# A change to a kernel

A Trainium2 kernel in raw Bass. Each change is traced through the code before it is run; then its result is given, and at the end why.

## The inputs

From the reference program:

~~~python
D_MODEL = 1024
BATCH = 1
SEQ = 512
DEPTH = 2
DEC_BATCH = 8
DEC_SEQ = 1
PAST_LEN = 1024
PAGE_SIZE = 128
N_HEADS = 8
N_KV = 2
HEAD_DIM = 64
GROUP = N_HEADS // N_KV
WINDOW = 128
BLOCK = WINDOW
GLA_HEADS = 4
GLA_DK = 64
GLA_DV = 128
GATE_RANK = 16
GATE_TAU = 16.0
CHUNK = 16
D_FF = 2816
N_EXPERTS = 8
TOP_K = 2
D_FF_EXPERT = 1408
N_DENSE = (DEPTH + 1) // 2
N_MOE = DEPTH // 2
EPS = 1e-6
Q_W = N_HEADS * HEAD_DIM
KV_W = N_KV * HEAD_DIM
GK_W = GLA_HEADS * GLA_DK
GV_W = GLA_HEADS * GLA_DV
PROJ_W = Q_W + 2 * KV_W + 2 * GK_W + 2 * GV_W + GATE_RANK + 2 * D_MODEL
kernel_name = 'hybrid_swa_gla_adaln_decode_step'
_drawn_inputs = setup_inputs
def setup_inputs(seed: int = 0) -> dict:
    key = jax.random.key(seed)
    ks = jax.random.split(key, 32)
    f32 = jnp.float32
    def nrm(k, shape, scale):
        return jax.random.normal(k, shape, f32) * scale
    cw = min(WINDOW, PAST_LEN)
    D = D_MODEL
    return {
        'x_prompt': nrm(ks[0], (BATCH, SEQ, D), 1.0),
        'x_sample': nrm(ks[1], (DEC_BATCH, DEC_SEQ, D), 1.0),
        'cache_k': nrm(ks[2], (DEPTH, DEC_BATCH, cw, N_KV, HEAD_DIM), 1.0),
        'cache_v': nrm(ks[3], (DEPTH, DEC_BATCH, cw, N_KV, HEAD_DIM), 1.0),
        'state_gla': nrm(ks[4], (DEPTH, DEC_BATCH, GLA_HEADS, GLA_DK, GLA_DV), 4.0),
        'c_prompt': nrm(ks[5], (BATCH, D), 1.0),
        'c_sample': nrm(ks[6], (DEC_BATCH, D), 1.0),
        'ada_w': nrm(ks[7], (DEPTH, D, 6 * D), 0.5 * D ** -0.5),
        'ada_b': nrm(ks[8], (DEPTH, 6 * D), 0.02),
        'norm1_g': 1.0 + nrm(ks[9], (DEPTH, D), 0.05),
        'norm2_g': 1.0 + nrm(ks[10], (DEPTH, D), 0.05),
        'w_in': nrm(ks[11], (DEPTH, D, PROJ_W), D ** -0.5),
        'q_norm_g': 1.0 + nrm(ks[12], (DEPTH, HEAD_DIM), 0.05),
        'k_norm_g': 1.0 + nrm(ks[13], (DEPTH, HEAD_DIM), 0.05),
        'attn_sinks': nrm(ks[14], (DEPTH, N_HEADS), 1.0),
        'gla_wa2': nrm(ks[15], (DEPTH, GATE_RANK, GK_W), GATE_RANK ** -0.5),
        'gla_ba': nrm(ks[16], (DEPTH, GK_W), 0.1),
        'gla_norm_g': 1.0 + nrm(ks[17], (DEPTH, GLA_DV), 0.05),
        'w_branch_a': nrm(ks[18], (DEPTH, Q_W, D), Q_W ** -0.5),
        'w_branch_b': nrm(ks[19], (DEPTH, GV_W, D), GV_W ** -0.5),
        'w_out': nrm(ks[20], (DEPTH, D, D), D ** -0.5),
        'ffn_w_gate': nrm(ks[21], (N_DENSE, D, D_FF), D ** -0.5),
        'ffn_w_up': nrm(ks[22], (N_DENSE, D, D_FF), D ** -0.5),
        'ffn_w_down': nrm(ks[23], (N_DENSE, D_FF, D), D_FF ** -0.5),
        'router_w': nrm(ks[24], (N_MOE, D, N_EXPERTS), D ** -0.5),
        'router_b': nrm(ks[25], (N_MOE, N_EXPERTS), 0.01),
        'moe_w_gate': nrm(ks[26], (N_MOE, N_EXPERTS, D, D_FF_EXPERT), D ** -0.5),
        'moe_w_up': nrm(ks[27], (N_MOE, N_EXPERTS, D, D_FF_EXPERT), D ** -0.5),
        'moe_w_down': nrm(ks[28], (N_MOE, N_EXPERTS, D_FF_EXPERT, D), D_FF_EXPERT ** -0.5),
    }
def setup_inputs(seed=0):
    import zlib
    import numpy as np
    out = dict(_drawn_inputs(seed))
    spreads = {}
    factors = {'q_norm_g': 8.0, 'attn_sinks': 20.65, 'gla_norm_g': 4.816, 'router_b': 5.544}
    for name, (base, spread) in spreads.items():
        noise = np.random.default_rng([zlib.crc32(name.encode()), seed]).standard_normal(out[name].shape)
        drawn = base * np.exp(spread * noise) if base else spread * noise
        out[name] = __import__('jax').numpy.asarray(drawn.astype(out[name].dtype))
    for name, factor in factors.items():
        out[name] = (out[name] * factor).astype(out[name].dtype)
    return out
~~~

## The kernel

This version passes the check below. Parts that the changes do not touch are left out, as marked.

~~~python
from contextlib import ExitStack
import numpy as np
import concourse.bass as bass
from concourse import mybir
F32 = mybir.dt.float32
F32R = mybir.dt.float32r
I32 = mybir.dt.int32
ACT = mybir.ActivationFunctionType
ALU = mybir.AluOpType
AX = mybir.AxisListType.X
P = 128
D = 1024
# ... lines 13 to 15 left out
N = T + NS
# ... lines 17 to 19 left out
NH, NKV, HD = 8, 2, 64
# ... lines 21 to 25 left out
FE = 11
# ... lines 27 to 30 left out
PAIRS = 3
# ... lines 32 to 50 left out
OPEN = 9
# ... lines 52 to 92 left out
def build(nc, xT, cT, wst, cst, sml, wa2, kcT, vc, st, yT, kp, vp, sp_, ks, vs, ss):
    ctx = ExitStack()
    with ctx:
# ... lines 96 to 108 left out
        def sem(name):
            name = STEPS[name][0] if name in STEPS else name
            if name not in sems:
                sems[name] = ctx.enter_context(nc.semaphore(name))
            return sems[name]
# ... lines 114 to 140 left out
        eps = fixed("eps", [P, 1])
# ... lines 142 to 207 left out
        nothing = at("nothing", [P, D], F32, G0 + 29696)
# ... lines 209 to 223 left out
        qrt = at("qrt", [P, 5, N], F32, G0 + 10400)
# ... lines 225 to 255 left out
        S = at("S", [P, NB, 2, 2, GV], F32, G0)
# ... lines 257 to 275 left out
        ps = ctx.enter_context(nc.psum_tensor("ps", [P, 8, 512], F32))
        def pair(p):
            return ps[:, 2 * p:2 * p + 2, 0:HN]
        def two(ap):
            return ap.rearrange("p (a b) -> p a b", a=2)
        base = {}
        jobs = {}
# ... lines 283 to 285 left out
        for l in range(L):
            ne = 2 if l == 0 else E
            for name, ns_, nj in (("n1", 0, 0 if l else 1), ("w1", W1, W1), ("qk", 0, 5), ("w3", W3, W3),
# ... lines 289 to 291 left out
                jobs[name, l] = j
# ... lines 293 to 304 left out
        def place_job(name, l, k, pairs=PAIRS):
            turn[0] = (turn[0] + 1) % pairs
            placed[jobs[name, l] + k] = (turn[0], used[turn[0]])
# ... lines 308 to 310 left out
        for l in range(L):
            for k in range(njobs["n1", l]):
                place_job("n1", l, k)
            for k in range(OPEN):
                place_job("w1", l, k)
                if 3 <= k < 8:
                    place_job("qk", l, k - 3)
            for k in range(OPEN, W1):
                place_job("w1", l, k, 2)
# ... lines 320 to 327 left out
        def psj(j0, k):
            return placed[j0 + k]
        def products_read(eng, name, l):
            for p in range(PAIRS):
                if ends[name, l][p]:
                    eng.wait_ge(acc_free[p], ends[name, l][p])
# ... lines 334 to 340 left out
        acc_free = [sem(f"acc_free{i}") for i in range(PAIRS)]
# ... lines 342 to 389 left out
        PER_LAYER = dict(sq_made=2 * KT, tn_made=2 * KT, hf_made=2 * KT, hfs_made=2, Hh_made=2 * KT, H_made=2 * KT,
# ... lines 391 to 395 left out
                         xs_made=3 * KT, hidh_made=2 * FE, hid_made=2 * FE,
# ... lines 397 to 401 left out
        def upto(name, l, n):
            if name in STEPS:
                shared, place = STEPS[name]
                return l * len(ORDERS[shared]) + place + n
            return n + l * PER_LAYER.get(name, 1)
# ... lines 407 to 477 left out
        def _(pool):
# ... lines 479 to 489 left out
            for l in range(L):
# ... lines 491 to 509 left out
                def keep_gate(m):
                    p, u = psj(jobs["w3", l], m)
                    pool.wait_ge(acc_free[p], u + 1)
# ... lines 513 to 549 left out
            for n in HT_ORDER:
                p, u = psj(jobs["ht", L - 1], HT_JOB[n])
                pool.wait_ge(acc_free[p], u + 1)
# ... lines 553 to 613 left out
        def _(pe):
# ... lines 615 to 630 left out
            def free_pair(j0, k):
                p, u = psj(j0, k)
                if u:
                    pe.wait_ge(acc_free[p], u)
# ... lines 635 to 663 left out
            def to_tokens(n):
                rows = block_rows(n)
                p = free_pair(jobs["ht", L - 1], HT_JOB[n])
# ... lines 667 to 670 left out
            def shift_logits():
                pe.wait_ge(sem("mod_made"), 4)
# ... lines 673 to 678 left out
            def raw_logits(k):
                p, u = psj(jobs["wo", L - 1], k)
                pe.wait_ge(acc_free[p], u + 1)
# ... lines 682 to 938 left out
            for l in range(L):
# ... lines 940 to 945 left out
                if l == 0:
                    pe.wait_ge(sem("const_in"), 16)
                    p = free_pair(jobs["n1", l], 0)
# ... lines 949 to 962 left out
                first_two(base["w1", l], jobs["w1", l], Hh, Hl, "H_made", upto("H_made", l, 0))
                later_chunk(0)
                later_chunk(1)
                def norm_sum(i):
                    p = free_pair(jobs["qk", l], i)
                    pe.wait_ge(sem("qsq_made"), upto("qsq_made", l, i + 1))
                    plain(p, blk, qsq[:, i, :], True, True).then_inc(acc_full[p], 1)
                for k in range(2, OPEN):
                    product8(base["w1", l], jobs["w1", l], k, 0, Hh, Hl)
# ... lines 972 to 1122 left out
                                           kt[q][64 * r:64 * r + 64, n, k0:k0 + rows],
                                           qt[64 * r:64 * r + 64, q, n * P + SUB * i:n * P + SUB * i + SUB],
                                           start=True, stop=True)
                    mm.then_inc(sem(f"at{n}_done"), 1)
                def new_read():
                    pe.wait_ge(sem("att_made"), upto("att_made", l, 3))
                    pe.wait_ge(sem("read_made"), upto("read_made", l, 1))
                    for b in range(NS):
                        for q in range(2):
                            c0 = b * GH + 2 * q
                            mm = pe.matmul(ps[:, 4, c0:c0 + 2], read[:, b, q, :], blk[:, 0:P:HD], start=True, stop=True)
                    mm.then_inc(sem("do_done"), 1)
                def state_read():
                    pe.wait_ge(sem("att_made"), upto("att_made", l, NB))
                    pe.wait_ge(sem("osmp_made"), upto("osmp_made", l, 1))
                    pe.wait_ge(sem("qe_made"), upto("qe_made", l, 1))
                    for n in range(NB):
                        for h in range(GH):
                            q, r = h // 2, h % 2
                            mm = pe.matmul(ps[:, 4 + h, n * P:n * P + P], gvt[:, n, h * GV:h * GV + GV], att[:, n, h, :],
                                           start=True, stop=n == 0)
                            if n:
                                mm = pe.matmul(ps[:, 4 + h, n * P:n * P + P], S[:, n - 1, q, r, :], qe[:, q, n * P:n * P + P],
                                               start=False, stop=True)
                    mm.then_inc(sem("o_done"), 1)
                def head_sums():
                    pe.wait_ge(sem("o_read"), upto("o_read", l, 1))
                    pe.wait_ge(sem("osq_made"), upto("osq_made", l, GH))
                    for half in range(2):
                        for h in range(GH):
                            mm = pe.matmul(ps[STRIP * h:STRIP * h + STRIP, 4 + half, 0:HN], ones[:, 0:STRIP],
                                           mf[:, h, half * HN:half * HN + HN], start=True, stop=True)
                    mm.then_inc(sem("gn_done"), 1)
                def heads_spread(h0):
                    if h0:
                        pe.wait_ge(sem("og_made"), upto("og_made", l, h0))
                    else:
                        pe.wait_ge(sem("gn_ri"), upto("gn_ri", l, 1))
                    for h in range(h0, h0 + 2):
                        for half in range(2):
                            mm = pe.matmul(ps[:, 4 + 2 * (h - h0) + half, 0:HN], ones[STRIP * h:STRIP * h + 1, :],
                                           mf[STRIP * h:STRIP * h + 1, 4, half * HN:half * HN + HN], start=True, stop=True)
                        mm.then_inc(sem(f"gb{h}_done"), 1)
                for k in range(OPEN, W1 + W3):
                    name, i = ("w1", k) if k < W1 else ("w3", k - W1)
                    sl, before = slab_ready(base[name, l], i, 0)
                    p = free_pair(jobs[name, l], i)
                    for b in range(KT):
                        if b == KT // 2 and 13 <= k < 19:
                            weights_turned(k - 11, 1)
                        blocks([(sl, b, Hh[:, b, :], Hl[:, b, :], p, b == 0, b == KT - 1, before if b == 0 else None, acc_full[p])])
                        if k == 23 and b == 4:
                            new_weights_turned()
                        if k == 24 and b == 3:
                            new_attend()
                    if k == OPEN:
                        pe.wait_ge(sem("mod_made"), 2 * l + 2)
                        pe.wait_ge(sem("qk_made"), upto("qk_made", l, 5))
                        products_read(pe, "qk", l)
                        values_turned()
                        new_decay()
                    if 12 <= k < 20:
                        attend(k - 12)
                    if 9 <= k < 17:
                        scores(k - 9)
                    if 11 <= k < 19:
                        weights_turned(k - 11, 0)
                    if k == 10:
                        decay()
                    if k == 17:
                        decay_sums()
                    if 18 <= k < 20:
                        state_values(k - 18)
                    if k == 20:
                        new_scores()
                    if k == 21:
                        new_rows()
                        keys_turned()
                    if k == 22:
                        state_adds()
                    if 24 <= k < 26:
                        new_state(k - 24)
                    if 26 <= k < 30:
                        block_attend(k - 26)
                    if k == 30:
                        new_read()
                    if k == 31:
                        state_read()
                    if k == 32:
                        head_sums()
                    if k == 34:
                        heads_spread(0)
                s0, j0 = base["br", l], jobs["br", l]
                pe.wait_ge(sem("da_read"), upto("da_read", l, 1))
                for br in range(2):
                    if br:
                        pe.wait_ge(sem("B_made"), upto("B_made", l, 4))
                    for mp in range(4):
                        sl, before = slab_ready(s0, 4 * br + mp, 0)
                        for m in range(2):
                            p = free_pair(j0, 8 * br + 2 * mp + m)
                            blocks([(sl, 4 * m + k, Bh[:, 4 * br + k, :], Bl[:, 4 * br + k, :], p, k == 0, k == 3,
                                     before if m == 0 and k == 0 else None, acc_full[p]) for k in range(4)])
                        if br == 0 and mp == 0:
                            heads_spread(2)
                def square_sum(k):
                    pe.wait_ge(sem("sq_made"), upto("sq_made", l, KT + k + 1))
                    return strip_sums(sq[:, k, :], k == 0, k == KT - 1)
                first_two(base["wo", l], jobs["wo", l], Hh, Hl, "M_made", upto("M_made", l, 0))
                if l:
                    pe.wait_ge(sem("rwg_made"), 2)
                for k in range(2, KT):
                    product8(base["wo", l], jobs["wo", l], k, 0, Hh, Hl)
                    if l:
                        router_sums(k - 2)
                    else:
                        square_sum(k - 2)
                if l == 0:
                    square_sum(KT - 2)
                    square_sum(KT - 1).then_inc(sem("norm_summed"), 1)
                else:
                    router_sums(KT - 2)
                    p = free_pair(jobs["ht", l], 0)
                    for t in range(2):
                        mm = pe.matmul(ps[:, 2 * p, t * P:t * P + P], ones, MSK, start=True, stop=t == 0)
                    pe.matmul(ps[:, 2 * p, P:2 * P], ones, ones, start=False, stop=True).then_inc(acc_full[p], 1)
                    for k in range(KT):
                        raw_logits(k)
                    router_sums(KT - 1).then_inc(sem("norm_summed"), 1)
                    pe.wait_ge(sem("hraw_made"), 1)
                    for k in range(KT):
                        mm = pe.matmul(ps[0:NS, 6, 48:48 + E], hf[:, k, T:N], sm[:, S_RW + k * E:S_RW + k * E + E],
                                       start=k == 0, stop=k == KT - 1)
                    mm.then_inc(sem("raw_done"), 1)
                    pe.wait_ge(sem("hf_made"), KT)
                    to_tokens(0)
                    pe.wait_ge(sem("ri_made"), nth_norm(l, 1))
                    pe.matmul(ps[:, 7, 192:192 + NS], ident[:, 3 * STRIP:3 * STRIP + 1].broadcast_to([P, P]), ri[:, P:SN],
                              start=True, stop=True)
                    pe.matmul(ps[:, 7, 200:200 + NB], ri[:, 0:P], ident[:, 0:P:STRIP], start=True, stop=True)
                    pe.matmul(ps[0:NS, 7, 200 + NB:201 + NB], ri[:, P:SN], ident[:, 3 * STRIP:3 * STRIP + 1], start=True, stop=True
                              ).then_inc(sem("ri_spread"), 1)
                    pe.wait_ge(sem("lgs_made"), 1)
                    pe.matmul(ps[:, 6, 0:NB * E], lgs[:], ident.rearrange("p (n c) -> p n c", n=NB)[:, :, 0:E], start=True, stop=True
                              ).then_inc(sem("rl_turned"), 1)
                    to_tokens(1)
                if l:
                    p = free_pair(jobs["ht", l], HT_JOB[1] + 1)
                    for k in range(KT):
                        mm = pe.matmul(ps[:, 2 * p + k // 4, (k % 4) * P:(k % 4) * P + P],
                                       mod[:, l, 3 * KT + k, 0:1].broadcast_to([P, P]), ident, start=True, stop=True)
                    mm.then_inc(acc_full[p], 1)
                    experts(l)
                    continue
                ne = 2
                s0, j0 = base["ff", l], jobs["ff", l]
                def next_square_sum(k):
                    pe.wait_ge(sem("sq_made"), upto("sq_made", 1, k + 1))
                    mm = strip_sums(sq_next[:, k % 2, :], k == 0, k == KT - 1)
                    mm.then_inc(sem("sq_read") if k + 1 < KT else sem("norm_summed"), 1)
                for k in range(2):
                    next_modulation(k)
                scales_spread(l, 1, scale_bank(l, 1))
                for k in range(2, EARLY):
                    next_modulation(k)
                first_two(s0, j0, Hh, Hl, "H_made", upto("H_made", l, KT))
                next_modulation(EARLY)
                next_modulation(EARLY + 1)
                for e in range(ne):
                    for k in range(0 if e else 2, 2 * FE):
                        sl, before = slab_ready(s0, k, e * FE)
                        p = free_pair(j0, e * 30 + k)
# ... lines 1295 to 1306 stand in the diff
                            blocks([(sl, bi % KT, hidh[:, k, :], hidl[:, k, :], p, k == 0, k == FE - 1,
                                     before if bi % KT == 0 else None, acc_full[p])])
                            if bi % KT == KT - 1:
                                next_modulation(EARLY + e * EXP_SLABS + 2 * FE + bi // KT)
                        if e and m:
                            next_square_sum(m - 1)
                next_square_sum(KT - 1)
        @block.scalar
        def _(act):
            steps = [0]
            def link(inst):
                steps[0] += 1
                inst.then_inc(sem("act_step"), 1)
                act.wait_ge(sem("act_step"), steps[0])
            def split_high(s0, k, i=0):
                sl, u = slot(s0, k + LEAD, i)
                r = r_use(s0, k + LEAD, i)
                act.wait_ge(raw_full[sl], 16 * (u + 1))
                if sl == SLOTS - 1:
                    act.wait_ge(split_used[sl], r + 1)
                elif not (isinstance(r, int) and r == 0):
                    act.wait_ge(split_used[sl], r)
                act.activation(wh[:, sl, :], raw[:, sl, :], ACT.Copy).then_inc(hi_made[sl], 1)
            def take(j0, k):
                p, u = psj(j0, k)
                act.wait_ge(acc_full[p], u + 1)
                return p
            def experts(l):
                p = take(jobs["ht", l], HT_JOB[1] + 1)
                act.activation(shift_rows[:].rearrange("p (a c) -> p a c", a=2), ps[:, 2 * p:2 * p + 2, :], ACT.Copy
                               ).then_inc(acc_free[p], 1)
                act.wait_ge(sem("rt_exp_in"), 1)
                act.activation(r1[5][:], r1[4][:], ACT.Exp).then_inc(sem("rt_exp"), 1)
                p = take(jobs["ht", l], HT_JOB[NB])
                act.activation(hT[NB][0:NS, :].rearrange("p (a c) -> p a c", a=2), ps[0:NS, 2 * p:2 * p + 2, :], ACT.Copy
                               ).then_inc(acc_free[p], 1)
                products_read(act, "wo", l)
                def features_high(seen, half, r, bank=4):
                    act.wait_ge(sem("xt_done"), seen + (r + 1))
                    act.activation(XE[half][:, 0, 4 * (r % 2):4 * (r % 2) + 4, (r // 2) * P:(r // 2) * P + P],
                                   ps[:, bank + r, :].rearrange("p (k c) -> p k c", k=4), ACT.Copy).then_inc(sem("XEh_made"), 1)
                def slab_high(i, k):
                    act.wait_ge(more_full[k % EXP_SLABS % RING], landed(i, k))
                    act.wait_ge(sem("slab_used"), i * PAIR_SLABS + (k + 1))
                    act.activation(split_pair(k % SPLITS)[0], ring(k % EXP_SLABS % RING), ACT.Copy).then_inc(sem("slab_high"), 1)
                for k in range(AHEAD):
                    slab_high(0, k)
                act.wait_ge(sem("order_made"), 1)
                for r in range(4):
                    features_high(0, 0, r)
                def narrow(i, r):
                    def gated(c):
                        rows = chunk_blocks(c) * FEW
                        act.wait_ge(sem("slab_used"), i * PAIR_SLABS + (SPLITS + EXP_SLABS + chunk_end(c) + 1))
                        act.activation(sgm[0:rows, c % 2, 0, 0:P], ps[0:rows, 2 * (c % 2), 0:P], ACT.Silu).then_inc(sem("silu_made"), 1)
                    def hidden_kept(c):
# ... lines 1363 to 1383 left out
                def small(i, r=0):
# ... lines 1385 to 1408 left out
                    if final:
                        for n in range(NB + 1):
                            rows = block_rows(n)
                            act.wait_ge(gathered[n], 32)
                            act.activation(Yg[n][0][0:rows, :], Yg[n][0][0:rows, :], ACT.Copy, scale=w_others[0:rows, 0, n:n + 1]
# ... lines 1414 to 1452 left out
                    large(i, 0)
                    small(i)
                for r in range(1, RANKS - 1):
                    large(full + r, r)
                    narrow(full + r, r)
                large(full + (RANKS - 1), RANKS - 1)
                small(full + (RANKS - 1), RANKS - 1)
            act.wait_ge(sem("c_landed"), 16)
            act.activation(c_pad[:, :, 0:9], c_in[:], ACT.Silu).then_inc(sem("c_made"), 1)
            def first_row(c):
                act.wait_ge(sem("ada_product"), CHUNK * (c + 1))
                if c > 1:
                    act.wait_ge(sem("ada_turned"), c - 1)
                act.activation(ada_row[:, c % 2, :], ps[:, first_bank(c), 0:SCOLS], ACT.Copy).then_inc(sem("row_made"), 1)
            def next_modulation(k):
                if k % CHUNK == 0 and 0 < k <= ADA:
                    act.wait_ge(sem("ada_product"), ada_slabs(k))
                    act.wait_ge(sem("ada_turned"), ada_chunks(k) - 2)
                    act.activation(ada_row[:, (k // CHUNK - 1) % 2, :], ps[:, 6, 0:SCOLS], ACT.Copy).then_inc(sem("row_made"), 1)
            first = base["w1", 0]
            for l in range(L):
                ne = 2 if l == 0 else E
                def norm(name, which):
                    if l == 0 and which == 0:
                        for k in range(KT):
                            act.wait_ge(sem(f"x_in{k // 4}"), 16)
                            act.activation(sq[:, k, :], x[:, k, :], ACT.Square).then_inc(sem("sq_made"), 1)
                        act.wait_ge(sem("eps_made"), 1)
                        p = take(jobs[name, l], 0)
                        act.activation(two(rt[:]), pair(p), ACT.Sqrt, bias=eps[:], scale=1.0 / D).then_inc(acc_free[p], 1)
                        for k in range(LEAD):
                            split_high(first, k - LEAD)
                        first_row(0)
                        first_row(1)
                    elif l == 1 and which == 1:
                        act.wait_ge(sem("norm_summed"), nth_norm(l, which))
                        act.activation(rt[:, 0:SN], ps[:, 7, 0:SN], ACT.Sqrt, bias=eps[:], scale=1.0 / D).then_inc(sem("rt_made"), 1)
                        p = take(jobs["ht", l], 0)
                        act.activation(iota[:], ps[:, 2 * p, 0:2 * P], ACT.Copy).then_inc(acc_free[p], 1)
                        return
                    else:
                        act.wait_ge(sem("norm_summed"), nth_norm(l, which))
                        act.activation(rt[:, 0:QN], ps[:, 7, 0:QN], ACT.Sqrt, bias=eps[:], scale=1.0 / D).then_inc(sem("rt_made"), 1)
                    act.wait_ge(sem("mod_made"), 2 * l + which + 1)
                    act.wait_ge(sem("hfs_made"), upto("hfs_made", l, which + 1))
                    act.activation(Hh[:, :, T:N], hs[:], ACT.Copy).then_inc(sem("Hhs_made"), 1)
                    for k in range(KT):
                        act.wait_ge(sem("tn_made"), upto("tn_made", l, which * KT + k + 1))
                        act.activation(Hh[:, k, 0:T], tn[:, k, 0:T], ACT.Identity, bias=mod[:, l, (3 * which) * KT + k, 0:1]
                                       ).then_inc(sem("Hh_made"), 1)
                norm("n1", 0)
                s0, j0 = base["w1", l], jobs["w1", l]
                def decay_exps():
                    act.wait_ge(sem("dlg_made"), upto("dlg_made", l, 1))
                    link(act.activation(lab[:], las[:], ACT.Abs))
                    link(act.activation(lab[:], lab[:], ACT.Exp, scale=-1.0))
# ... lines 1509 to 1518 stand in the diff
                        weights_copied(k - 11, 1)
                    p = take(jobs["w1", l], k)
                    if Z_Q <= k < Z_Q + 5:
                        act.activation(two(qsq[:, k - Z_Q, :]), pair(p), ACT.Square).then_inc(sem("qsq_made"), 1)
                    act.activation(two(z[:, k, :]), pair(p), ACT.Copy).then_inc(acc_free[p], 1)
                def w3_tile(k):
                    split_high(base["w3", l], k)
                    if STAGES <= k < HELD:
                        act.wait_ge(sem("spilled"), upto("spilled", l, 16 * (k + 1 - STAGES)))
                    if k == 0 and l:
                        act.wait_ge(sem("x_spilled"), 16)
                    if k == HELD:
                        act.wait_ge(sem("cache_out"), upto("cache_out", l, 5 * 16))
                    if W1 + k < 19:
                        weights_copied(W1 + k - 11, 1)
                    p = take(jobs["w3", l], k)
                    if k < HELD:
                        act.activation(two(stage[:, k % STAGES, :]), pair(p), ACT.Copy).then_inc(acc_free[p], 1)
                    else:
                        act.activation(two(g[:, k, :]), pair(p), ACT.Sigmoid).then_inc(acc_free[p], 1)
                def weights_copied(t, c):
                    act.wait_ge(sem("pt_done"), upto("pt_done", l, turns(t, c) + 1))
                    if c:
                        act.wait_ge(sem("av_done"), upto("av_done", l, t - 1))
                    act.activation(PT[t % 2][:, c, :], ps[:, 6, :], ACT.Copy).then_inc(sem("pt_copied"), 1)
                def attended_high(t):
                    n, h = t // 2, 2 * (t % 2)
                    act.wait_ge(sem("av_done"), upto("av_done", l, t + 1))
                    act.activation(Bh[:, h:h + 2, n * P:n * P + P], ps[:, 7, 0:256].rearrange("p (t c) -> p t c", t=2), ACT.Copy).then_inc(sem("avh_made"), 1)
                def exps(t):
                    W = 2 * P if t > 1 else P
                    act.wait_ge(sem("soft_in"), upto("soft_in", l, t + 1))
                    for h in range(4):
                        act.activation(scb[t % 4][:, h, 0:W], scb[t % 4][:, h, 0:W], ACT.Exp, bias=nmx[:, t % 2, h:h + 1],
                                       accum_out=rs[:, t % 2, h:h + 1])
                    act.activation(esk[:, t % 2, 0:4], sk[:, t % 2, 0:4], ACT.Exp).then_inc(sem("exp_done"), 1)
                def group_high(h):
                    act.wait_ge(sem("og_made"), upto("og_made", l, h + 1))
                    act.activation(Bh[:, 4 + h, :], z[:, Z_Q + h, :], ACT.Copy).then_inc(sem("Bh_made"), 1)
                def gates_opened(i):
                    act.wait_ge(sem("gates_back"), upto("gates_back", l, 32))
                    for m in (2 * i, 2 * i + 1):
                        act.activation(g[:, GATE_A + m, :], g[:, GATE_A + m, :], ACT.Sigmoid).then_inc(sem("ga_made"), 1)
                def kt_exps(q):
                    for n in range(NB):
                        for i in range(NI):
                            k0 = SUB * i * (i + 1) // 2
                            ref = n * P + SUB * i + SUB // 2 - 1
                            mm = act.activation(kt[q][:, n, k0:k0 + SUB * (i + 1)], cum[:, q, n * P:n * P + SUB * (i + 1)],
                                                ACT.Exp, scale=-1.0, bias=cum[:, q, ref:ref + 1])
                    mm.then_inc(sem("kt1_exp" if q else "kt0_exp"), 1)
                for k in range(W1 + W3):
                    if k < W1:
# ... lines 1572 to 1580 stand in the diff
                    if 12 <= k < 20:
                        attended_high(k - 12)
                    if 11 <= k < 19:
                        weights_copied(k - 11, 0)
                    if k == 12:
                        act.activation(lab[:], lab[:], ACT.Ln, bias=1.0).then_inc(sem("lab_made"), 1)
                        act.activation(lt[:], lt[:], ACT.Ln, bias=1.0).then_inc(sem("lt_made"), 1)
                    if 9 <= k < 17:
                        exps(k - 9)
                    if k == 17:
                        act.wait_ge(sem("cum_done"), upto("cum_done", l, 1))
                        act.activation(cum[:], ps[:, 4:6, :], ACT.Copy).then_inc(sem("cum_made"), 1)
                        act.wait_ge(sem("cum_made"), upto("cum_made", l, 1))
                        act.wait_ge(sem("qs_made"), upto("qs_made", l, 1))
                        act.activation(qe[:], cum[:], ACT.Exp).then_inc(sem("qe_exp"), 1)
                    if k == 18:
                        act.wait_ge(sem("gvt0_done"), upto("gvt0_done", l, 1))
                        act.activation(gvt[:, 0:2, :], ps[:, 4:6, :], ACT.Copy).then_inc(sem("gvt0_made"), 1)
                        act.wait_ge(sem("qt_in"), upto("qt_in", l, 1))
                        act.activation(qt[:], qt[:], ACT.Exp).then_inc(sem("qt_exp"), 1)
                    if k == 19:
                        act.wait_ge(sem("gvt1_done"), upto("gvt1_done", l, 1))
                        act.activation(gvt[:, 2:4, :], ps[:, 4:6, :], ACT.Copy).then_inc(sem("gvt1_made"), 1)
                        for q in range(2):
                            for n in range(NB):
                                last = n * P + P - 1
                                act.activation(kd[:, q, n * P:n * P + P], cum[:, q, n * P:n * P + P], ACT.Exp, scale=-1.0,
                                               bias=cum[:, q, last:last + 1])
                        act.activation(dec[:], cum[:, :, P - 1::P], ACT.Exp).then_inc(sem("kd_exp"), 1)
                    if k == 20:
                        act.wait_ge(sem("dsoft_in"), upto("dsoft_in", l, 1))
                        link(act.activation(scs[:], scs[:], ACT.Exp))
                        act.activation(ses[:], sts[:], ACT.Exp).then_inc(sem("dexp_done"), 1)
                        kt_exps(1)
                    if k == 21:
                        act.wait_ge(sem("kdt_done"), upto("kdt_done", l, 1))
                        act.wait_ge(sem("cache_out"), upto("cache_out", l, 2 * 16))
                        act.wait_ge(sem("kc_made"), upto("kc_made", l, 1))
                        act.activation(kdt[:].rearrange("p (a b) c -> p a (b c)", a=2), ps[:, 4:6, :], ACT.Copy
                                       ).then_inc(sem("kdt_made"), 1)
                    if k == 22:
                        act.wait_ge(sem("dpt_done"), upto("dpt_done", l, 1))
                        act.activation(pT[:].rearrange("p b h -> p (b h)"), ps[:, 6, 0:NS * NH], ACT.Copy
                                       ).then_inc(sem("pT_made"), 1)
                        act.activation(dcs[:].rearrange("p q b -> p (q b)"), ps[:, 6, 2 * P:2 * P + 2 * NS], ACT.Exp, scale=1.0 / 16
                                       ).then_inc(sem("dcs_made"), 1)
                        kt_exps(0)
                    if k == 23:
                        act.wait_ge(sem("dav_done"), upto("dav_done", l, 1))
                        dav = ps[:, 7, 0:NS * NH].rearrange("p (b k t) -> p k t b", b=NS, k=NKV)
                        for kv in range(NKV):
                            hp = slice(64 * kv, 64 * kv + 64)
                            act.activation(Bh[hp, 0:4, T:N], dav[hp, kv], ACT.Copy).then_inc(sem("dah_made"), 1)
                    if k == 30:
                        act.wait_ge(sem("do_done"), upto("do_done", l, 1))
                        act.activation(osmp[:], ps[:, 4, 0:GH * NS].rearrange("p (b h) -> p h b", b=NS), ACT.Copy, scale=0.125
                                       ).then_inc(sem("osmp_made"), 1)
                    if k == 31:
                        act.wait_ge(sem("o_done"), upto("o_done", l, 1))
                        act.activation(z[:, Z_Q:Z_Q + 4, 0:T], ps[:, 4:8, :], ACT.Copy, scale=0.125)
# ... lines 1641 to 1645 left out
                    if k == 32:
                        act.wait_ge(sem("gn_done"), upto("gn_done", l, 1))
                        act.activation(two(mf[:, 4, :]), pair(2), ACT.Sqrt, bias=eps[:], scale=1.0 / GV).then_inc(sem("gn_root"), 1)
# ... lines 1649 to 1666 left out
                def square(k):
                    p, u = psj(jobs["wo", l], k)
                    act.wait_ge(acc_free[p], u + 1)
                    act.activation(sq[:, k, :], x[:, k, :], ACT.Square).then_inc(sem("sq_made"), 1)
                for k in range(KT):
                    if l == 0 or k + LEAD < KT:
                        split_high(base["wo", l], k)
                    if k == 1:
                        act.activation(spare[:], eps[:], ACT.Sqrt)
# ... lines 1676 to 1679 left out
                s0, j0 = base["ff", l], jobs["ff", l]
# ... lines 1681 to 1683 left out
                def next_square(k):
                    p, u = psj(j0, 30 + 2 * FE + k)
                    act.wait_ge(acc_free[p], u + 1)
# ... lines 1687 to 1689 left out
                for e in range(ne):
                    for m in range(FE):
                        split_high(s0, 2 * m, e * FE)
                        next_modulation(EARLY + e * EXP_SLABS + 2 * m)
                        p = take(j0, e * 30 + 2 * m)
                        act.activation(two(sg[:, m % 2, :]), pair(p), ACT.Silu).then_inc(acc_free[p], 1)
                        split_high(s0, 2 * m + 1, e * FE)
                        next_modulation(EARLY + e * EXP_SLABS + 2 * m + 1)
                        p, u = psj(j0, e * 30 + 2 * m + 1)
                        act.wait_ge(acc_free[p], u + 1)
                        act.activation(hidh[:, m, :], hm[:, m % 3, :], ACT.Copy).then_inc(sem("hidh_made"), 1)
                    for k in range(FE):
                        split_high(s0, 2 * FE + k, e * FE)
                        if e and k == 0:
                            act.activation(spare[:], eps[:], ACT.Sqrt)
# ... lines 1705 to 1710 left out
        def _(dve):
# ... lines 1712 to 1721 left out
            def take(j0, k):
                p, u = psj(j0, k)
                dve.wait_ge(acc_full[p], u + 1)
                return p
# ... lines 1726 to 1728 left out
            dve.memset(eps[:], EPS).then_inc(sem("eps_made"), 1)
# ... lines 1730 to 1741 left out
            def modulation(l, c0):
                dve.wait_ge(sem("ada_turned"), l * (ADA // CHUNK) + ADA // CHUNK)
                link(mod_added(l, c0, ADA // CHUNK))
                for w in range(2):
                    if c0 <= 3 * w + 1:
                        gain_made(l, w).then_inc(sem("mod_made"), 1)
            def add_residual(l, p, m, which, n_tmp):
# ... lines 1749 to 1756 left out
                dve.tensor_tensor(x[:, m, T:N], x[:, m, T:N], xs_tmp[:, m % 2, :], ALU.add).then_inc(acc_free[p], 1)
            def experts(l):
                def flat(t):
                    return t[:].rearrange("p q n -> p (q n)")
                def to_rows(n):
                    p = take(jobs["ht", l], HT_JOB[n])
                    dve.scalar_tensor_tensor(out=hT[n][:].rearrange("p (a c) -> p a c", a=2), in0=ps[:, 2 * p:2 * p + 2, :],
                                             scalar=ri_tok[:, n:n + 1], in1=shift_rows[:].rearrange("p (a c) -> p a c", a=2),
                                             op0=ALU.mult, op1=ALU.add).then_inc(acc_free[p], 1)
                p, u = psj(jobs["ht", l], HT_JOB[1] + 1)
                dve.wait_ge(acc_free[p], u + 1)
# ... lines 1768 to 2010 left out
            for l in range(L):
                ne = 2 if l == 0 else E
                def norm(name, which):
                    gain, shift = (3 * which + 1) * KT, 3 * which * KT
                    if l or which:
                        bank = scale_bank(l, which)
                        ri_all, ri_s = pair(bank // 2), ps[:, bank + 1, HN - NS:HN]
                    else:
                        ri_all, ri_s = two(ri[:]), ri[:, T:N]
                    def scaled(k):
                        dve.scalar_tensor_tensor(out=two(tn[:, k, :]), in0=two(x[:, k, :]), scalar=mod[:, l, gain + k, 0:1], in1=ri_all,
# ... lines 2022 to 2025 left out
                    else:
                        p, u = psj(jobs[name, l], 0)
                        dve.wait_ge(acc_free[p], u + 1)
                        link(dve.reciprocal(ri[:], rt[:]))
                    if l == 0 and which == 0:
                        for k in range(LEAD):
                            split_low(base["w1", 0], k - LEAD)
# ... lines 2033 to 2035 left out
                    else:
                        dve.wait_ge(sem("mod_made"), 2 * l + which + 1)
# ... lines 2038 to 2042 left out
                    if l == 0 and which == 0:
# ... lines 2044 to 2046 left out
                        mod_added(0, 0, 1).then_inc(sem("mod_made"), 1)
                        dve.wait_ge(sem("mod_made"), 1)
# ... lines 2049 to 2061 left out
                def low(k):
                    if k < W1:
                        split_low(base["w1", l], k)
                    else:
                        split_low(base["w3", l], k - W1)
                def normalised(i):
                    p, u = psj(jobs["qk", l], i)
                    dve.wait_ge(acc_free[p], u + 1)
                    link(dve.reciprocal(qrt[:, i, :], qrt[:, i, :]))
                    gain = qg8[:, l:l + 1] if i < 4 else sm[:, S_QK + 2 * l + 1:S_QK + 2 * l + 2]
                    dve.scalar_tensor_tensor(out=z[:, Z_Q + i, :], in0=z[:, Z_Q + i, :], scalar=gain, in1=qrt[:, i, :],
# ... lines 2073 to 2122 left out
                def group_normed(h):
                    dve.wait_ge(sem(f"gb{h}_done"), upto(f"gb{h}_done", l, 1))
                    link(dve.scalar_tensor_tensor(out=two(z[:, Z_Q + h, :]), in0=two(z[:, Z_Q + h, :]),
                                                  scalar=sm[:, S_GN + l:S_GN + l + 1], in1=pair(2 + h % 2),
# ... lines 2127 to 2135 left out
                for k in range(W1 + W3):
# ... lines 2137 to 2142 left out
                    if 4 <= k < OPEN:
                        normalised(k - 4)
                    if k == 8:
                        if l == 0:
                            modulation(0, FIRST // CHUNK)
                        p, u = psj(jobs["w1", l], Z_GA)
                        dve.wait_ge(acc_free[p], u + 1)
# ... lines 2150 to 2258 left out
                s0, j0 = base["br", l], jobs["br", l]
                for mp in range(4):
# ... lines 2261 to 2271 left out
                    for m in range(2):
                        p = take(j0, 2 * mp + m)
                        dve.tensor_tensor(two(g[:, GATE_A + 2 * mp + m, :]), two(g[:, GATE_A + 2 * mp + m, :]), pair(p), ALU.mult
                                          ).then_inc(acc_free[p], 1)
                dve.wait_ge(sem("ga_made"), upto("ga_made", l, HELD - GATE_A))
                products_read(dve, "w3", l)
                for mp in range(4):
                    split_low(s0, 4 + mp)
                    for m in range(2):
                        p = take(j0, 8 + 2 * mp + m)
                        dve.tensor_tensor(two(mf[:, 2 * mp + m, :]), two(g[:, GATE_B + 2 * mp + m, :]), pair(p), ALU.mult
                                          ).then_inc(acc_free[p], 1)
                    p, u = psj(j0, 8 + 2 * mp + 1)
                    dve.wait_ge(acc_free[p], u + 1)
                    p, u = psj(j0, 8 + 2 * mp)
                    dve.wait_ge(acc_free[p], u + 1)
# ... lines 2288 to 2295 left out
                s0, j0 = base["wo", l], jobs["wo", l]
                for k in range(KT):
                    if l == 0 or k + LEAD < KT:
                        split_low(s0, k)
                    p = take(j0, k)
                    add_residual(l, p, k, 0, upto("xs_made", l, k + 1))
                    if l:
                        p, u = psj(j0, k)
                        dve.wait_ge(acc_free[p], u + 1)
# ... lines 2305 to 2348 left out
                s0, j0 = base["ff", l], jobs["ff", l]
                for e in range(ne):
                    for m in range(FE):
                        split_low(s0, 2 * m, e * FE)
                        p, u = psj(j0, e * 30 + 2 * m)
                        dve.wait_ge(acc_free[p], u + 1)
                        split_low(s0, 2 * m + 1, e * FE)
                        p = take(j0, e * 30 + 2 * m + 1)
                        dve.tensor_tensor(two(hm[:, m % 3, :]), two(sg[:, m % 2, :]), pair(p), ALU.mult
                                          ).then_inc(acc_free[p], 1)
                        dve.wait_ge(sem("hidh_made"), upto("hidh_made", l, e * FE + m + 1))
                        dve.tensor_tensor(hidl[:, m, :], hm[:, m % 3, :], hidh[:, m, :].bitcast(F32), ALU.subtract
                                          ).then_inc(sem("hid_made"), 1)
                    if e:
                        modulation(1, 0)
                        dve.wait_ge(sem("mod_made"), 4)
# ... lines 2365 to 2367 left out
                    for k in range(FE):
                        split_low(s0, 2 * FE + k, e * FE)
                        for m in range(KT):
                            if (m * FE + FE - 1) // KT == k:
                                p = take(j0, e * 30 + 2 * FE + m)
                                add_residual(l, p, m, 1, e * KT + upto("xs_made", l, KT + m + 1))
def slabs(inputs):
# ... lines 2375 to 2381 left out
    for l in range(L):
        w = inputs["w_in"][l]
        q = w[:, 0:512].reshape(D, 2, 4, HD).transpose(0, 2, 1, 3).reshape(D, 512)
# ... lines 2385 to 2390 left out
        wa_ = inputs["w_branch_a"][l].reshape(2, 4, HD, D).transpose(1, 0, 2, 3).reshape(512, D)
# ... lines 2392 to 2416 left out
def constants():
# ... lines 2418 to 2421 left out
    c[:, C_BLK:C_BLK + P] = (i[:, None] // HD) == (i[None] // HD)
# ... lines 2423 to 2435 left out
def kernel(**inputs):
# ... lines 2437 to 2471 left out
    def token_rows(a):
        return a.transpose(0, 2, 1).reshape(L, 1, P, NKV, HD)
    return (y[None, 0:T], y[T:N, None],
            token_rows(r["kp"]), token_rows(r["vp"]),
            r["sp"].reshape(L, 2, GK, 2, GV).transpose(0, 3, 1, 2, 4).reshape(L, 1, GH, GK, GV),
            r["ks"].transpose(0, 2, 3, 1).reshape(L, NS, P, NKV, HD),
            r["vs"].transpose(0, 2, 1, 3).reshape(L, NS, P, NKV, HD),
            r["ss"].reshape(L, 2, GK, NS, 2, GV).transpose(0, 3, 4, 1, 2, 5).reshape(L, NS, GH, GK, GV))
~~~

## The check

Each version is built for the chip and then run in the instruction-level simulator with its race detector on. The run must end, and the outputs must be finite and agree with the reference within bounds. A version can fail by a data race, a semaphore race, a deadlock, NaN or inf, wrong values, a read of memory that it has not written, or a refusal by the build. The simulator fills memory that was never written with NaN and refuses most reads of bytes that still belong to an earlier tile. The race detector takes semaphore waits and drains, with what follows from them, as order. Queue order serves between TensorE's matmuls and transposes, except in the row-tile case below; on another engine it does not order a compute instruction's write after an earlier compute instruction's read, whatever the distance. It also counts as data races, when nothing orders them, two engines on one PSUM bank and 32-partition quadrant, reads included; two matmuls from different row tiles of one tiling mode into one bank and quadrant; and two Pool instructions in which different Q7 cores both read or both write the same 16 partitions, the cores being counted from each operand's start partition. A wait on an engine's compute instruction covers its earlier compute instructions. Most reads of SBUF or PSUM bytes last written under another tensor's name are refused, padding included.

## Change 1, to the kernel above

~~~diff
--- before.py
+++ after.py
@@ -1295,12 +1295,13 @@
                         blocks([(sl, b, Hh[:, b, :], Hl[:, b, :], p, b == 0, b == KT - 1,
                                  before if b == 0 else None, acc_full[p]) for b in range(KT)])
                         next_modulation(EARLY + e * EXP_SLABS + k)
-                    pe.wait_ge(sem("hid_made"), upto("hid_made", l, (e + 1) * FE))
-                    if e:
-                        pe.wait_ge(sem("mod_made"), 4)
                     for m in range(KT):
                         p = free_pair(j0, e * 30 + 2 * FE + m)
+                        if e and m == 1:
+                            pe.wait_ge(sem("mod_made"), 4)
                         for k in range(FE):
+                            if m == 0:
+                                pe.wait_ge(sem("hid_made"), upto("hid_made", l, e * FE + k + 1))
                             bi = m * FE + k
                             if bi % KT == 0:
                                 sl, before = slab_ready(s0, 2 * FE + bi // KT, e * FE)
@@ -1509,10 +1510,15 @@
                     act.wait_ge(sem("plg_made"), upto("plg_made", l, 1))
                     link(act.activation(lt[:], la[:], ACT.Abs))
                     link(act.activation(lt[:], lt[:], ACT.Exp, scale=-1.0))
+                def root_taken(i):
+                    p = take(jobs["qk", l], i)
+                    act.activation(two(qrt[:, i, :]), pair(p), ACT.Sqrt, bias=eps[:], scale=1.0 / HD).then_inc(acc_free[p], 1)
                 def w1_tile(k):
                     if l == 0 and 0 < k <= 8 and k % 2 == 0:
                         first_row(1 + k // 2)
                     split_high(base["w1", l], k)
+                    if 4 <= k < OPEN:
+                        root_taken(k - 4)
                     if k == 11:
                         decay_exps()
                     if 13 <= k:
@@ -1572,9 +1578,6 @@
                         w1_tile(k)
                     else:
                         w3_tile(k - W1)
-                    if 4 <= k < OPEN:
-                        p = take(jobs["qk", l], k - 4)
-                        act.activation(two(qrt[:, k - 4, :]), pair(p), ACT.Sqrt, bias=eps[:], scale=1.0 / HD).then_inc(acc_free[p], 1)
                     if k == OPEN:
                         act.wait_ge(sem("vt_done"), upto("vt_done", l, 1))
                         act.activation(vtok[:].rearrange("p a b -> p (a b)"), ps[:, 6, :], ACT.Copy).then_inc(sem("vtok_made"), 1)
~~~

### Trace

**Step 1. The diff, hunk by hunk.**
- Hunk 1 (PE, layer 0 `ff`): the wait on `hid_made` for `(e + 1) * FE` becomes one wait per `k` at `m == 0`. The `mod_made` wait of 4 moves to `e and m == 1`, after `free_pair`.
- Hunk 2 (ACT): `root_taken(i)` is defined. It takes job `qk i`, writes `qrt[:, i, :]` and increments `acc_free[p]`. It is called in `w1_tile(k)` for 4 <= k < 9, after `split_high` and before `take(jobs["w1", l], k)`.
- Hunk 3 (ACT): the same read of job `qk k-4`, formerly after `w1_tile(k)`, goes away.

**Step 2. Hunk 1, the counts.** `hid_made` has 2*FE = 22 per layer, and DVE increments it once per `m` in each `e`. PE at e=0 waits for 1, 2, ..., 11, one before each k. At e=1 it waits for 12, ..., 22. `hidh[:, k]` and `hidl[:, k]` are read after count e*11+k+1. That DVE subtract itself waited on `hidh_made` at the same index, so both halves are covered. For m >= 1 the k=10 wait of m=0 has already passed on the same queue.

**Step 3. Hunk 1, can PE now stall in the middle of a group?** At m=0 the slabs are 22 (bi=0) and 23 (bi=8). ACT and DVE need gate and up products 0 to 21 to finish `hidh` and `hidl`, and PE has issued all of them. `next_modulation` falls at bi=7. ACT's counterpart for slab 22 comes after its eleven `hidh` copies, and those need nothing from the down products. `free_pair` for job e*30+22 needs an older gate or up product to be read, and that read does not depend on the down phase either. No cycle is visible, though the body of PE's `next_modulation` is left out.

**Step 4. Hunk 1, what else did `mod_made` >= 4 guard?** Its visible consumer is `next_square_sum(m - 1)`, first called after m=1. The new wait is at the head of m=1, so it still precedes that call. DVE reaches `modulation(1, 0)` after its eleven products and before its first down `take`. Delaying PE's wait by one output tile therefore gives DVE nothing to wait for from PE. Down product m=0 writes only its own pair. This hunk closes.

**Step 5. Hunks 2 and 3, PE and ACT order.** Placement runs w1_3, qk0, w1_4, qk1, w1_5, qk2, w1_6, qk3, w1_7, qk4, w1_8. ACT formerly took w1_4, qk0, w1_5, qk1, ..., w1_8, qk4. It now takes qk0, w1_4, qk1, w1_5, ..., qk4, w1_8, which is the placement order. Could `take(qk0)` hang? `norm_sum(0)` needs `qsq_made` >= 1, which ACT makes at tile Z_Q. Its call site is left out. If PE follows placement, qk0 precedes w1_4, so the passing code itself needs Z_Q <= 3, and ACT has passed iteration 3. At k=8, qk4 needs the square of tile Z_Q+4 <= 7, also past. No hang.

**Step 6. `acc_free` counts.** Each pair's jobs are now freed in exactly their placement order, so `u + 1` still names the right read. All these increments come from ACT, in one stream. No semaphore race follows.

**Step 7. `qrt` and the operands.** `qrt` starts at G0+10400 and holds 5*520*4 = 10400 bytes. The same instruction with the same operands only moves up. `eps` was ordered for ACT earlier by `eps_made`. DVE `normalised(i)` waits on the freeing of qk i and reads `z[:, Z_Q + i]`, which ACT wrote at iteration Z_Q+i <= i+3. That is before the root at i+4, so it is still covered. Other tenants of those bytes are left out.

**Step 8. What did the old position cover?** A wait on an engine's compute instruction covers its earlier compute instructions. Formerly root 4 came after the copy of w1_8: `act.activation(two(z[:, k, :]), pair(p), ACT.Copy)`. Whoever waited for `qk_made` 5 (DVE, behind root 4) thereby knew that w1_8's pair was read and z[:, 8] was written. Now root 4 precedes that copy, so the same wait covers tiles 0 to 7 only.

**Step 9. Who relies on that?** PE at k == OPEN = 9 executes `pe.wait_ge(sem("qk_made"), upto("qk_made", l, 5))` and `products_read(pe, "qk", l)`, then `values_turned()`, `new_decay()` and `scores(0)`. From here w1 jobs use only pairs 0 and 1 (`place_job("w1", l, k, 2)`), so banks 4 and 5 pass to attention. `cum` later uses `ps[:, 4:6, :]`, and bank 6 holds the turned values and weights. Four heads by 256 scores need two banks, which points to 4 and 5; the body of `scores` is left out.

Does `products_read` cover w1_8? It waits on `ends["qk", l]`. w1_8 is placed after qk4, and no printed line in that loop sets `ends` after w1_8. A count kept as qk jobs are placed stops at qk4.

**Step 10. Which pair has w1_8?** In layer 0 the n1 job is first. If it takes pair 0, w1_0 is sequence number 1 and w1_8 is number 14, so 14 mod 3 = 2, banks 4 and 5. Then w1_9 goes to (2+1) mod 2 = pair 1, and its `free_pair` waits for qk4 (number 13). So PE enters the OPEN block with nothing that names w1_8's read. The qk jobs in pair 2 are numbers 5 and 11, so `products_read` stops at qk3 there. If n1 starts in pair 1 instead, w1_8 is in pair 0 and w1_10's `free_pair` orders it. The initial `turn` is left out.

**Step 11. Other orders that might rescue it.** `mod_made` 2l+2 comes from DVE, behind root 4 at most. `slab_ready` for slab 9 depends on a `split_high` from iteration 9-LEAD, before the w1_8 copy. DVE's wait at k == 8 on Z_GA covers w1_8 only if Z_GA is 8 or more. PE's own w1_8 products say nothing of ACT's read. The PSUM page of the Trainium skill says that two engines on one bank and quadrant raise a collision, so a PE write beside ACT's read is a fault, whatever the columns.

**Step 12. Weighing.** Hunk 1 looks sound. The root move keeps every count and cannot hang on the printed lines. Its weak point is the lost order between ACT's copy of w1_8 and PE's work in iteration 9, in banks 4 and 5, or in z[:, 8] if `values_turned` reads that tile. The start of `turn` and the bodies of `scores` and `values_turned` decide it, and they are unseen. The likelier forecast, narrowly, is a data race reported between PE and ACT on w1_8's pair.

Verdict before the run: it fails with a data race (chance of passing: 47 in 100).

### Result

The version failed with a data race.

~~~text
PsumBankConflict: PSUM bank conflict (core 0): PE WRITE(ps) and the earlier Activation READ(ps) both use PSUM bank 4, partitions 0-31, and nothing orders them: the earlier instruction is Activation instruction #55 and engine PE is only synchronized with Activation instructions through #54.
Prior Instruction I-18105 : ACT Activation wait:S[acc_full2]>=5 out=[dt.float32@z_57_set+4160:[[7800, 128], [1, 520]]] in=[dt.float32@ps_set+2048:[[4096, 128], [512, 2], [1, 260]], 0, 1, 0] func=ActivationFunctionType.Copy  update:S[acc_free2]++1
Current Instruction I-4485 :  PE Matmult out=[dt.float32@ps_set+2048:[[4096, 128], [1, 128]]] in=[dt.float32@z_57_set+2600:[[7800, 64], [1, 128]], dt.float32@z_57_set+520:[[7800, 64], [1, 128]]] start_tensor_calc=True stop_tensor_calc=True tile_size=(64, 128) tile_position=(0, 0) 
~~~

## Trying a fix

Steps 8 to 10 found this. Activation instruction #55 is the `z[:, 8]` copy (8*520 = 4160), reading pair 2 from bank 4. #54 is likely root 4. PE's write is likely `scores(0)`. PE needs a wait on w1_8's own read, which keeps every root moved.

~~~diff
--- before.py
+++ after.py
@@ -1180,4 +1180,6 @@
                         pe.wait_ge(sem("qk_made"), upto("qk_made", l, 5))
                         products_read(pe, "qk", l)
+                        p, u = psj(jobs["w1", l], OPEN - 1)
+                        pe.wait_ge(acc_free[p], u + 1)
                         values_turned()
                         new_decay()
~~~

`u + 1` on w1_8's own pair counts exactly the copy that ends its use, in either layer, before PE enters banks 4 and 5. ACT makes that copy in iteration 8 from a product PE has already issued, so no cycle forms. The remaining risk is a left-out reader of `z[:, 8]`, or another tenant of the `qrt` bytes, that relied on the old position of the roots. Both look less likely than a pass. Chance of passing: 82 in 100.

The patched version passed the check.

The run confirms that a wait on the copy of w1_8 restores the lost order, with all five roots still moved; the patched version was not run on a chip. It cures the fault and gives up the overlap of that copy with `values_turned()` and `new_decay()`. Another place is ACT's queue, with root 4 alone back behind the copy (not run). That #54 is root 4 follows from the printed `w1_tile`, which at k = 8 issues nothing between that root and the copy. Naming `scores(0)` rested on left-out lines, as "likely" said. Hunk 1 was not tested alone.

## Why change 1 failed

A wait on an engine's compute instruction covers its earlier compute instructions, by the check's text. In the passing kernel root 4 followed the copy of w1_8, so every wait on that root also stood for the copy. The change put the root first, so PE, whose waits now reach only #54, could write bank 4 while ACT still read it.

The PSUM page of the Trainium skill says that a TensorE write beside a ScalarE read of one bank and quadrant spoils data, so on a chip the copied values could be wrong whenever the two overlap (not run).

The trace in hindsight. The forecast was right. Steps 8 to 10 decided it, and they hold: number 14 is the fifth job on pair 2 after 2, 5, 8 and 11, which matches `acc_full2` >= 5. Step 10 rested on an unseen start of `turn`, and step 9 on the unseen body of `scores`. The message settles pair 2 and a PE write to bank 4, and `z` tiles 5 and 1 as its operands point to `Z_Q` = 1, inside step 5's bound. The doubt about `z[:, 8]` in `values_turned` stays open, and the patched version's wait covers that read too.

To carry over. When an instruction is moved ahead of another on the same engine, list every wait on the moved instruction and check whether it also stood for the one it used to follow, above all where that one reads PSUM banks that pass to another use.
